# A change to a kernel

A Trainium2 kernel in Tile. Each change is traced through the code before it is run; then its result is given, and at the end why.

## The inputs

From the reference program:

~~~python
D_MODEL = 1024
BATCH = 1
SEQ = 512
DEPTH = 2
GRID_W = 64
CTX_LEN = 256
N_MOD = 9
D_FF = 2816
ALPHA = (2 * DEPTH) ** 0.25
BETA = (8 * DEPTH) ** -0.25
EPS = 1e-6
A_HEADS = 6
A_KV_HEADS = 2
HEAD_DIM = 64
ROPE_THETA = 10000.0
Q_BLOCK = 128
HY_WIDTH = 256
HY_EMB = 33
HY_BANDS = (HY_EMB - 1) // 2
HY_ORDER = 64
HY_TARGET = 1e-2
HY_FAST = 0.3
HY_SLOW = 1.5
C_HEADS = 6
C_Q_LORA = 256
C_KV_LORA = 128
C_NOPE = 64
C_ROPE = 32
C_V = 64
A_WIDTH = A_HEADS * HEAD_DIM
C_WIDTH = C_HEADS * C_V
D_MIX = A_WIDTH + HY_WIDTH + C_WIDTH
A_COLS = (A_HEADS + 2 * A_KV_HEADS) * HEAD_DIM
B_COLS = 3 * HY_WIDTH
C_COLS = C_Q_LORA + C_KV_LORA + C_ROPE
P_IN = A_COLS + B_COLS + C_COLS
kernel_name = "hybrid_parallel_gqa_hyena_mla_block"
~~~

The reference program's inputs, by name, type and shape:

~~~text
x: float32 [1, 512, 1024]
c: float32 [1, 1024]
ctx: float32 [1, 256, 1024]
c_ctx: float32 [1024]
ada_w: float32 [2, 1024, 9216]
ada_b: float32 [2, 9216]
ffn1_w_gu: float32 [2, 1024, 5632]
ffn1_w_down: float32 [2, 2816, 1024]
ffn2_w_gu: float32 [2, 1024, 5632]
ffn2_w_down: float32 [2, 2816, 1024]
ln_g: float32 [2, 3, 1024]
ln_b: float32 [2, 3, 1024]
w_in: float32 [2, 1024, 1824]
w_out: float32 [2, 1024, 1024]
a_q_norm: float32 [2, 64]
a_k_norm: float32 [2, 64]
hy_conv_w: float32 [2, 3, 768]
hy_conv_b: float32 [2, 768]
hy_f_w1: float32 [2, 33, 64]
hy_f_b1: float32 [2, 64]
hy_f_w2: float32 [2, 64, 64]
hy_f_b2: float32 [2, 64]
hy_f_w3: float32 [2, 64, 64]
hy_f_b3: float32 [2, 64]
hy_f_w4: float32 [2, 64, 512]
hy_f_freq: float32 [2, 64]
hy_bias: float32 [2, 256]
mla_q_norm: float32 [2, 256]
mla_kv_norm: float32 [2, 128]
mla_w_uq: float32 [2, 256, 576]
mla_w_ukv: float32 [2, 128, 768]
~~~

## The kernel

This version passes the check below. Parts that the changes do not touch are left out, as marked.

~~~python
import math
from contextlib import ExitStack
import numpy as np
import concourse.bass as bass
import concourse.tile as tile
from concourse import mybir
from concourse._compat import with_exitstack
from concourse.masks import make_identity
F32 = mybir.dt.float32
F32R = mybir.dt.float32r
I32 = mybir.dt.int32
AF = mybir.ActivationFunctionType
ALU = mybir.AluOpType
AX = mybir.AxisListType
PSUM = bass.MemoryType.PSUM
DRAM = bass.MemoryType.DRAM
L = 2
D = 1024
SEQ = 512
CTX = 256
NTOK = SEQ + CTX
NT = NTOK // 128
NLT = SEQ // 128
KT = D // 128
DFF = 2816
NF = DFF // 128
ALPHA = (2 * L) ** 0.25
EPS = 1e-6
PARTS = (6, 6, 4, 6)
MAGIC = 12582912.0
TWO_PI_1 = 6.28125
TWO_PI_2 = 0.0019350051879882812
TWO_PI_3 = 2.0 * math.pi - TWO_PI_1 - TWO_PI_2
U_BUFS = 18
W_BUFS = 12
RAW_BUFS = 3
TMP_BUFS = 4
class Core:
    def __init__(self, ctx, tc, a, out):
        self.tc, self.nc, self.a, self.out = tc, tc.nc, a, out
        pool = lambda name, bufs, **k: ctx.enter_context(tc.tile_pool(name=name, bufs=bufs, **k))
        self.cpool = pool("consts", 1)
        self.lpool = pool("layer", 1)
        self.hpool = pool("hid", 1)
        self.upool = pool("units", U_BUFS)
        self.wpool = pool("weights", W_BUFS)
        self.rpool = pool("raw", RAW_BUFS)
        self.tpool = pool("temps", TMP_BUFS)
        self.spool = pool("small", 8)
        self.dpool = pool("scratch", 1, space=DRAM)
        self.ppool = pool("psum", 4, space=PSUM)
        self.n = 0
        self.flip = 0
        nc = self.nc
        self.H = self.hpool.tile([128, KT, NTOK], F32R, tag="Hhi", name="Hhi")
        self.Hl = self.hpool.tile([128, KT, NTOK], F32R, tag="Hlo", name="Hlo")
        self.ident = self.const([128, 128], "ident")
        make_identity(nc, self.ident)
        self.ones = self.const([128, 128], "ones")
        nc.gpsimd.memset(self.ones, 1.0)
    def nm(self, s):
        self.n += 1
        return f"{s}_{self.n}"
    def const(self, shape, tag, dt=F32, pool=None):
        return (pool or self.cpool).tile(shape, dt, tag=tag, name=self.nm(tag))
    def unit(self, dt=F32):
        return self.upool.tile([128, 1024], dt, tag="u", name=self.nm("u"))
    def tmp(self):
        return self.tpool.tile([128, 1024], F32, tag="t", name=self.nm("t"))
    def small(self, n=32):
        return self.spool.tile([128, 32], F32, tag="s", name=self.nm("s"))[:, :n]
    def ps(self):
        return self.ppool.tile([128, 1024], F32, tag="p", name=self.nm("p"))
    def load(self, dst, src):
        self.nc.sync.dma_start(dst, src)
    def copy(self, out, in_):
        self.flip ^= 1
        if self.flip:
            self.nc.scalar.copy(out, in_)
        else:
            self.nc.vector.tensor_copy(out, in_)
    def weights(self, src, n, after=None):
        nc = self.nc
        raw = self.rpool.tile([128, 1024], F32, tag="r", name=self.nm("raw"))
        self.load(raw[:, :n], src)
        hi = self.wpool.tile([128, 1024], F32R, tag="w", name=self.nm("whi"))
        lo = self.wpool.tile([128, 1024], F32R, tag="w", name=self.nm("wlo"))
        if after is None:
            nc.scalar.copy(hi[:, :n], raw[:, :n])
        else:
            with self.tc.issue_after(after):
                nc.scalar.copy(hi[:, :n], raw[:, :n])
        nc.vector.tensor_tensor(lo[:, :n], raw[:, :n], hi[:, :n].bitcast(F32), ALU.subtract)
        return hi, lo
    def mm3(self, out, sh, sl, mh, ml, first, last):
        mm = self.nc.tensor.matmul
        mm(out, sh, mh, start=first, stop=False)
        mm(out, sh, ml, start=False, stop=False)
        return mm(out, sl, mh, start=False, stop=last)
    def split(self, hi, lo, src, scale=None):
        nc = self.nc
        if scale is None:
            nc.scalar.copy(hi, src)
            nc.vector.tensor_tensor(lo, src, hi.bitcast(F32), ALU.subtract)
        else:
            nc.scalar.activation(hi, src, AF.Copy, scale=scale)
            nc.vector.scalar_tensor_tensor(lo, src, scale, hi.bitcast(F32), ALU.mult, ALU.subtract)
    def rsqrt(self, y, v, t):
        ts, tt = self.nc.vector.tensor_scalar, self.nc.vector.tensor_tensor
        stt = self.nc.vector.scalar_tensor_tensor
        one = v.shape[-1] == 1
        def vyy(t):
            if one:
                stt(t, v, y, y, ALU.mult, ALU.mult)
            else:
                tt(t, v, y, ALU.mult)
                tt(t, t, y, ALU.mult)
# ... lines 118 to 132 left out
    def norm_stats(self, x):
        nc = self.nc
        st = self.small(24)
# ... lines 136 to 142 left out
        return r[:, 1:2], r[:, 3:4]
    def pre(self, l, j, x, kind, rescale=True):
        nc = self.nc
        rstd, nmr = self.norm_stats(x)
        hn = self.tmp()
        nc.scalar.activation(hn, x, AF.Identity, bias=nmr, scale=rstd)
        if rescale:
            nc.gpsimd.tensor_scalar(x, x, ALPHA, None, ALU.mult)
        p = self.ps()
        for k in range(KT):
            nc.tensor.transpose(p[:, 128 * k:128 * k + 128], hn[:, 128 * k:128 * k + 128], self.ident)
        h = self.tmp()
        i = 0 if j < NLT else 1
        sh, sc = self.mcol[l][kind], self.mcol[l][kind + 1]
        for k in range(KT):
            nc.scalar.activation(h[:, 128 * k:128 * k + 128], p[:, 128 * k:128 * k + 128], AF.Identity,
                                 bias=sh[:, k, i:i + 1], scale=sc[:, k, i:i + 1])
        h = h.rearrange("p (k t) -> p k t", k=KT)
        hi, lo = self.H[:, :, 128 * j:128 * j + 128], self.Hl[:, :, 128 * j:128 * j + 128]
        nc.scalar.copy(hi, h)
        nc.vector.tensor_tensor(lo, h, hi.bitcast(F32), ALU.subtract)
    def post(self, j, P, acc, c0, gate, gb):
        nc = self.nc
        t = self.tmp()
        n = D - c0
        nc.vector.tensor_tensor(t[:, :n], acc, gate[:, c0:], ALU.mult)
        nc.gpsimd.tensor_tensor(P[:, c0:], P[:, c0:], t[:, :n], ALU.add)
        rstd, nmr = self.norm_stats(P)
        nc.scalar.activation(P, P, AF.Identity, bias=nmr, scale=rstd)
        nc.gpsimd.tensor_tensor(P, P, gb[0], ALU.mult)
        nc.vector.tensor_tensor(P, P, gb[1], ALU.add)
    def gates(self, l, kind):
        g = []
        for i in range(2 if (l == 0 or kind == 2) else 1):
            t = self.unit()
            self.load(t, self.grow[l][kind][i].partition_broadcast(128))
            g.append(t)
        return g
    def gain(self, l, i):
        g, b = self.unit(), self.unit()
        self.load(g, self.a["ln_g"][l, i].partition_broadcast(128))
        self.load(b, self.a["ln_b"][l, i].partition_broadcast(128))
        return g, b
    def ada_setup(self):
        nc = self.nc
# ... lines 188 to 193 left out
        self.grow = [{k: self.dpool.tile([2, D], F32, tag=f"grow{l}{k}", name=f"grow{l}{k}") for k in (2, 5, 8)}
                     for l in range(L)]
    def ada(self, l, kind, big=False):
        nc = self.nc
        p = self.ps()
        for k in range(KT):
            w = self.unit() if big else self.rpool.tile([128, 1024], F32, tag="r", name=self.nm("adaw"))
            self.load(w, self.a["ada_w"][l, k, :, kind * D:(kind + 1) * D])
            for j in range(4):
                nc.tensor.matmul(p[32 * j:32 * j + 32, 0:256], self.cpad[:, k, :], w[:, 256 * j:256 * j + 256],
                                 start=k == 0, stop=k == KT - 1, tile_position=(0, 32 * j))
        m = self.tmp()
        self.load(m[:, 256:512], self.a["ada_b"][l, kind].unsqueeze(1).broadcast_to([4, 32, 256]))
        nc.vector.tensor_tensor(m[:, 0:256], p[:, 0:256], m[:, 256:512], ALU.add)
        if kind % 3 == 2:
            if kind != 5:
                nc.vector.tensor_scalar(m[:, 0:256], m[:, 0:256], 0.5, None, ALU.mult)
            for j in range(4):
                self.load(self.grow[l][kind][:, 256 * j:256 * j + 256], m[32 * j:32 * j + 2, 0:256])
            return
        q = self.ps()
        for h in range(2):
            nc.tensor.transpose(q[:, 128 * h:128 * h + 128], m[:, 128 * h:128 * h + 128], self.ident)
        src = q[:, 0:256].rearrange("p (h j r) -> p h j r", h=2, j=4)[:, :, :, 0:2]
        dst = self.mcol[l][kind].rearrange("p (j h) i -> p h j i", h=2)
        for h in range(2):
            nc.vector.tensor_scalar(dst[:, h], src[:, h], 1.0 if kind % 3 == 1 else 0.0, None, ALU.add)
    def ffn(self, l, s, ntok, P, fillers=()):
# ... lines 222 to 227 left out
        F = 0
        fillers = list(fillers)
        for pi, n in enumerate(PARTS):
            acts = []
            for f2 in range(0, n, 2):
                aLh, aLl = self.unit(F32R), self.unit(F32R)
                aC = None if lat_only else self.unit(F32R).rearrange("p (f s t) -> p f s t", f=2, s=2)
                wts, pc = [], None
                def lat(f):
                    gu = [self.weights(wgu[l, F + f2 + f, i], 1024) for i in range(2)]
                    wts.append(gu)
# ... lines 239 to 264 left out
            def stat(f, j):
                aLh, aLl, aC = acts[f // 2]
                if j < NLT:
                    c = 512 * (f % 2) + 128 * j
                    return aLh[:, c:c + 128], aLl[:, c:c + 128]
                c = 128 * (j - NLT)
                return aC[:, f % 2, 0, c:c + 128], aC[:, f % 2, 1, c:c + 128]
# ... lines 272 to 310 left out
            F += n
    def act(self, g, u, hi, lo, n):
        nc = self.nc
        t = self.tmp()[:, :n]
        nc.scalar.activation(t, g, AF.Silu)
        nc.vector.tensor_tensor(t, t, u, ALU.mult)
        nc.scalar.copy(hi, t)
        nc.gpsimd.tensor_tensor(lo, t, hi.bitcast(F32), ALU.subtract)
# ... lines 319 to 324 left out
        src, k = x[:33, :n], 33
# ... lines 326 to 384 left out
    def filter_setup(self):
# ... lines 386 to 392 left out
        for l, n in ((0, SEQ), (0, CTX), (1, SEQ)):
            self.spec[l, n] = self.dpool.tile([128, 2, 2 * n], F32, tag=f"spec{l}{n}", name=f"spec{l}{n}")
    def rms(self, ssq, n):
        w = ssq.shape[-1]
        v, y, t = self.small(w), self.small(w), self.small(w)
        self.nc.vector.tensor_scalar(v, ssq, 1.0 / n, EPS, ALU.mult, ALU.add)
        self.rsqrt(y, v, t)
        return y
    def head_norm(self, p, nh, dst):
        nc = self.nc
        sq = self.tmp()[:, :64 * nh]
        nc.scalar.activation(sq, p, AF.Square)
        ss = self.small(nh)
        nc.vector.tensor_reduce(ss, sq.rearrange("p (h d) -> p h d", h=nh), AX.X, ALU.add)
        r = self.rms(ss, 64)
        nc.vector.tensor_tensor(dst.rearrange("p (h d) -> p h d", h=nh), p.rearrange("p (h d) -> p h d", h=nh),
                                r.unsqueeze(2).broadcast_to([128, nh, 64]), ALU.mult)
    def rope(self, dst, src, nh, d, ct, st, t):
        gp = self.nc.gpsimd.tensor_tensor
        h2 = d // 2
        s = src.rearrange("p (h d) -> p h d", h=nh)
        tt = t.rearrange("p (h d) -> p h d", h=nh)
        bc = lambda x, n: x.unsqueeze(1).broadcast_to([128, nh, n])
        gp(tt[:, :, :h2], s[:, :, h2:], bc(st[:, :h2], h2), ALU.mult)
        gp(tt[:, :, h2:], s[:, :, :h2], bc(st[:, h2:], h2), ALU.mult)
        gp(s, s, bc(ct, d), ALU.mult)
        for x in dst:
            gp(x, s, tt, ALU.add)
# ... lines 421 to 432 left out
    def mix_setup(self):
        a = self.a
        self.ropeC = self.const([128, 2, NLT, 32], "ropeC")
        self.load(self.ropeC, a["ropeC"])
    def proj(self, l, name, nu, ku, n, toks, use):
        ws = [self.weights(self.a[name][l, i], ku * n) for i in range(nu)]
        for j in toks:
            p = self.ps()[:, :n]
            for k in range(KT):
                wh, wl = ws[k // ku]
                c = (k % ku) * n
                jj = slice(128 * j, 128 * j + 128)
                self.mm3(p, self.H[:, k, jj], self.Hl[:, k, jj], wh[:, c:c + n], wl[:, c:c + n], k == 0, k == KT - 1)
            use(j, p)
    def mix(self, l, need_ctx):
        nc, a, tc = self.nc, self.a, self.tc
        T = nc.tensor.transpose
        toks = range(NT)
        qtoks = range(NT if need_ctx else NLT)
        nq = len(qtoks)
        streams = ((0, NLT), (NLT, NT)) if need_ctx else ((0, NLT),)
        both = ((0, NLT), (NLT, NT))
        self.rope_tables(l)
        lc = lambda shape, tag, src: (lambda t: (self.load(t, src), t)[1])(self.const(shape, tag, pool=self.lpool))
        convw = lc([128, 6, 4], "convw", a["hy_conv"][l])
        dskip = lc([128, 2], "dskip", a["hy_bias"][l])
        mlag = lc([128, 3], "mlag", a["mla_g"][l])
        kL = [self.unit(F32R) for _ in range(2)]
        kC = self.unit(F32R)
        V = [self.unit() for _ in range(3)]
        Vj = lambda j, c0, c1: V[j // 2][:, 512 * (j % 2) + c0:512 * (j % 2) + c1]
        cT = [self.wpool.tile([128, 1024], F32R, tag="w", name=self.nm("ckv")) for _ in range(2)]
        kR = self.unit(F32R)
        kvt = {}
        def use_kv(j, p):
            t = self.unit()
            kvt[j] = t
            lat = j < NLT
            kn = self.tmp()
            self.head_norm(p[:, 0:128], 2, kn[:, 0:128])
            kd = t[:, 0:256].rearrange("p (h r d) -> p h r d", h=2, r=2)
            if lat:
                self.rope([kd[:, :, r] for r in range(2)], kn[:, 0:128], 2, 64, self.rtab[:, 2, j], self.rtab[:, 3, j],
                          kn[:, 128:256])
            else:
                for r in range(2):
                    nc.gpsimd.tensor_tensor(kd[:, :, r], kn[:, 0:128].rearrange("p (h d) -> p h d", h=2),
                                            self.qkg[:, 2].unsqueeze(1).broadcast_to([128, 2, 64]), ALU.mult)
            nc.scalar.copy(Vj(j, 0, 128), p[:, 128:256])
            ss = self.small(1)
            nc.scalar.activation(kn[:, 256:384], p[:, 256:384], AF.Square, accum_out=ss)
            r = self.rms(ss, 128)
            nc.scalar.activation(t[:, 256:384], p[:, 256:384], AF.Copy, scale=r)
            kr = t[:, 384:480].rearrange("p (r d) -> p r d", r=3)
            if lat:
                nc.scalar.copy(kn[:, 384:416], p[:, 384:416])
                self.rope([kr[:, r:r + 1] for r in range(3)], kn[:, 384:416], 1, 32, self.ropeC[:, 0, j],
                          self.ropeC[:, 1, j], kn[:, 416:448])
            else:
                nc.scalar.copy(kr, p[:, 384:416].unsqueeze(1).broadcast_to([128, 3, 32]))
# ... lines 493 to 527 left out
        QL = [self.unit(F32R) for _ in range(3)]
        QC = [self.unit(F32R) for _ in range(2)] if need_ctx else None
        qst = lambda QL, QC, h, j: (QL[h // 2][:, 512 * (h % 2) + 128 * j:512 * (h % 2) + 128 * j + 128] if j < NLT else
                                    QC[h // 4][:, 256 * (h % 4) + 128 * (j - NLT):256 * (h % 4) + 128 * (j - NLT) + 128])
        def stack(dst, p, odd):
            o = 64 * odd
            src, hi, lo = p[o:o + 64], dst[o:o + 64], dst[64 - o:128 - o]
            nc.scalar.copy(hi, src)
            nc.vector.tensor_tensor(lo, src, hi.bitcast(F32), ALU.subtract)
        for j0, j1 in streams:
            n = 128 * (j1 - j0)
            for hp in range(3):
                p = self.ps()[:, :n]
                for j in range(j0, j1):
                    T(p[:, 128 * (j - j0):128 * (j - j0) + 128], qtj(j)[:, 128 * hp:128 * hp + 128], self.ident)
                for r in range(2):
                    h = 2 * hp + r
                    dst = (QL[h // 2][:, 512 * (h % 2):512 * (h % 2) + 512] if j0 == 0 else
                           QC[h // 4][:, 256 * (h % 4):256 * (h % 4) + 256])
                    stack(dst, p, r)
        cqt = [self.unit() for _ in range((nq + 3) // 4)]
        cqj = lambda j: cqt[j // 4][:, 256 * (j % 4):256 * (j % 4) + 256]
        def use_cq(j, p):
            t, ss = self.tmp(), self.small(1)
            nc.scalar.activation(t[:, :256], p, AF.Square, accum_out=ss)
            r = self.rms(ss, 256)
            nc.scalar.activation(cqj(j), p, AF.Copy, scale=r)
        self.proj(l, "w_cq", 2, 4, 256, qtoks, use_cq)
        cqL = [self.wpool.tile([128, 1024], F32R, tag="w", name=self.nm("cqL")) for _ in range(2)]
        cqC = self.wpool.tile([128, 1024], F32R, tag="w", name=self.nm("cqC")) if need_ctx else None
        cqs = lambda k, j0, j1: ((cqL[0][:, 512 * k + 128 * j0:512 * k + 128 * j1],
                                  cqL[1][:, 512 * k + 128 * j0:512 * k + 128 * j1]) if j0 < NLT else
                                 (cqC[:, 256 * k + 128 * (j0 - NLT):256 * k + 128 * (j1 - NLT)],
                                  cqC[:, 512 + 256 * k + 128 * (j0 - NLT):512 + 256 * k + 128 * (j1 - NLT)]))
        for j0, j1 in streams:
            for k in range(2):
                p = self.ps()[:, :128 * (j1 - j0)]
                for j in range(j0, j1):
                    T(p[:, 128 * (j - j0):128 * (j - j0) + 128], cqj(j)[:, 128 * k:128 * k + 128], self.ident)
                hi, lo = cqs(k, j0, j1)
                self.split(hi, lo, p, mlag[:, k:k + 1])
        hyL = [self.unit() for _ in range(2)]
        hyC = self.unit() if need_ctx else None
        hys = lambda i, s: (hyL[i // 2][:, 512 * (i % 2):512 * (i % 2) + 512] if s == 0 else
                            hyC[:, 256 * i:256 * i + 256])
        for ch in range(2):
# ... lines 574 to 597 left out
        def score_a(S, h, j):
            q = qst(QL, QC, h, j)
            kv = h // 3
            for i in range(2):
                if j < NLT:
                    nc.tensor.matmul(S[:, 0:512], q, kL[i][:, 512 * kv:512 * kv + 512], start=i == 0, stop=i == 1)
                o = 512 if j < NLT else 0
                nc.tensor.matmul(S[:, o:o + 256], q, kC[:, 512 * i + 256 * kv:512 * i + 256 * kv + 256],
                                 start=i == 0, stop=i == 1)
        for hp in range(3):
# ... lines 608 to 613 left out
        for j in toks:
# ... lines 615 to 617 left out
            p = self.ps()[:, :384]
            self.mm3(p, st[0], st[1], uq2[0][:, 512:896], uq2[1][:, 512:896], True, True)
            nc.scalar.copy(Vj(j, 128, 512), p)
        CS = 96 ** -0.5
        qr = [self.unit() for _ in range((nq + 1) // 2)]
        qrj = lambda j: qr[j // 2][:, 512 * (j % 2):512 * (j % 2) + 192]
        for j in qtoks:
            p = self.ps()[:, :192]
            for i in range(2):
                for k in range(2):
                    hi, lo = cqs(k, j, j + 1)
                    nc.tensor.matmul(p, (hi, lo)[i].bitcast(F32), uqr[:, k], start=i + k == 0, stop=i + k == 2)
            if j < NLT:
                t = self.tmp()
                nc.scalar.mul(t[:, 0:192], p, CS)
                self.rope([qrj(j).rearrange("p (h d) -> p h d", h=6)], t[:, 0:192], 6, 32, self.ropeC[:, 0, j],
                          self.ropeC[:, 1, j], t[:, 192:384])
            else:
                nc.scalar.mul(qrj(j), p, CS)
        last = None
        for hp in range(3):
            QN, QR = self.unit(F32R), self.unit(F32R)
            QX = self.unit(F32R) if need_ctx else None
            KN = [self.unit(F32R) for _ in range(2)]
            KX = self.unit(F32R)
            for r in range(2):
                h = 2 * hp + r
                for s, (j0, j1) in enumerate(both):
                    n = 128 * (j1 - j0)
                    p = self.ps()[:, :n]
                    self.mm3(p, uk[0][:, 128 * h:128 * h + 128], uk[1][:, 128 * h:128 * h + 128],
                             cT[s][:, 0:n], cT[s][:, n:2 * n], True, True)
                    if s == 0:
                        self.split(KN[0][:, 512 * r:512 * r + 512], KN[1][:, 512 * r:512 * r + 512], p)
                    else:
                        self.split(KX[:, 256 * r:256 * r + 256], KX[:, 512 + 256 * r:768 + 256 * r], p)
                wq, o = (uq1, 256 * h) if h < 4 else (uq2, 256 * (h - 4))
                for s, (j0, j1) in enumerate(streams):
                    n = 128 * (j1 - j0)
                    p = self.ps()
                    for k in range(2):
                        c = o + 128 * k
                        hi, lo = cqs(k, j0, j1)
                        last = self.mm3(p[:, :n], wq[0][:, c:c + 128], wq[1][:, c:c + 128], hi, lo, k == 0, k == 1)
                    dst = QN[:, 512 * r:512 * r + 512] if s == 0 else QX[:, 256 * r:256 * r + 256]
                    nc.scalar.mul(dst, p[:, :n], CS)
                    nc.vector.scalar_tensor_tensor(dst[64:128], p[64:128, :n], CS, dst[64:128].bitcast(F32),
                                                   ALU.mult, ALU.subtract)
                    for j in range(j0, j1):
                        x = self.small(32)
                        c = 512 + 128 * (j - j0)
                        t3 = self.spool.tile([128, 96], F32, tag="q3", name=self.nm("q3"), bufs=4)
                        nc.gpsimd.tensor_copy(t3.rearrange("p (r d) -> p r d", r=3),
                                              qrj(j)[:, 32 * h:32 * h + 32].unsqueeze(1).broadcast_to([128, 3, 32]))
                        T(p[:96, c:c + 128], t3, self.ident)
                    dst = QR[:96, 512 * r:512 * r + 512] if s == 0 else QX[:96, 512 + 256 * r:768 + 256 * r]
                    nc.scalar.copy(dst, p[:96, 512:512 + n])
                    nc.vector.tensor_tensor(dst[32:64], p[32:64, 512:512 + n], dst[32:64].bitcast(F32), ALU.subtract)
            def score_c(S, h, j):
                r = h % 2
                if j < NLT:
# ... lines 679 to 684 left out
                for i in range(2):
                    if j < NLT:
                        nc.tensor.matmul(S[:, 0:512], qn, KN[i][:, 512 * r:512 * r + 512], start=i == 0, stop=False)
                    nc.tensor.matmul(S[:, o:o + 256], qn, KX[:, 512 * i + 256 * r:512 * i + 256 * r + 256],
                                     start=i == 0, stop=False)
                if j < NLT:
                    nc.tensor.matmul(S[:, 0:512], qr_, kR[:96, 0:512], start=False, stop=True)
                nc.tensor.matmul(S[:, o:o + 256], qr_, kR[:96, 512:768], start=False, stop=True)
            ev = self.attend(score_c, lambda h, j: Vj(j, 128 + 64 * h, 192 + 64 * h), 2 * hp, qtoks, 5 + hp)
            if hp == 1:
                self.after = ev
    def attend(self, score, vals, h0, qtoks, kt):
        nc = self.nc
        o = self.ps()
        for j in qtoks:
            keys = range(NT) if j < NLT else range(NLT, NT)
            n = 128 * len(keys)
            pts = []
            for r in range(2):
                S = self.ps()
                score(S, h0 + r, j)
                st = self.small(3)
                nc.vector.tensor_reduce(st[:, 0:1], S[:, :n], AX.X, ALU.max, negate=True)
                P = self.tmp()
                e = nc.scalar.activation(P[:, :n], S[:, :n], AF.Exp, bias=st[:, 0:1], accum_out=st[:, 1:2])
                nc.vector.reciprocal(st[:, 2:3], st[:, 1:2])
                nc.gpsimd.tensor_scalar(P[:, :n], P[:, :n], st[:, 2:3], None, ALU.mult)
                p = self.ps()
                for i in range(len(keys)):
                    nc.tensor.transpose(p[:, 128 * i:128 * i + 128], P[:, 128 * i:128 * i + 128], self.ident)
                PT = self.tmp()
                self.copy(PT[:, :n], p[:, :n])
                pts.append(PT)
            for i, k in enumerate(keys):
                for r in range(2):
                    nc.tensor.matmul(o[64 * r:64 * r + 64, 128 * j:128 * j + 128], vals(h0 + r, k),
                                     pts[r][:, 128 * i:128 * i + 128], start=i == 0, stop=i == len(keys) - 1,
                                     tile_position=(0, 64 * r))
        n = 128 * len(qtoks)
        self.split(self.H[:, kt, :n], self.Hl[:, kt, :n], o[:, :n])
        return e.ins
    def hyena(self, l, hys, dskip, streams):
        nc, a = self.nc, self.a
        for s, (j0, j1) in enumerate(streams):
            nt = j1 - j0
            n = 128 * nt
            uT = self.unit()
            p = self.ps()
            for j in range(nt):
                for c in range(2):
                    nc.tensor.transpose(p[:, 256 * j + 128 * c:256 * j + 128 * c + 128],
                                        hys(c, s)[:, 128 * j:128 * j + 128], self.ident)
            self.copy(uT[:, :256 * nt], p[:, :256 * nt])
            tb, U = [], []
            r = 1024 // n
            for i in range(2):
                us = []
                for q in range((nt * n + 1023) // 1024):
                    u = self.unit()
                    m = min(r, nt)
                    self.load(u.rearrange("p (m k) -> p m k", k=n)[:, :m],
                              a[f"hy_t{n}"][i, r * q:r * q + m].rearrange("m p k -> p m k"))
                    us.append(u)
                tb.append(us)
            at = lambda i, t, c, w: tb[i][(t * n + c) // 1024][:, (t * n + c) % 1024:(t * n + c) % 1024 + w]
            for i in range(2):
                p = self.ps()
                for k in range(nt):
                    for t in range(nt):
                        nc.tensor.matmul(p[:, 256 * k:256 * k + 256], at(i, t, 128 * k, 128),
                                         uT[:, 256 * t:256 * t + 256], start=t == 0, stop=t == nt - 1)
                U.append(p)
            w = 256 * nt
            G = self.unit(), self.unit()
            for i in range(2):
                self.load(G[i][:, :w], self.spec[l, n][:, i])
            Y = self.unit(), self.unit()
            t = self.tmp()
            tt = nc.vector.tensor_tensor
            tt(Y[0][:, :w], U[0][:, :w], G[0][:, :w], ALU.mult)
            tt(Y[1][:, :w], U[0][:, :w], G[1][:, :w], ALU.mult)
            tt(t[:, :w], U[1][:, :w], G[1][:, :w], ALU.mult)
            nc.gpsimd.tensor_tensor(Y[0][:, :w], Y[0][:, :w], t[:, :w], ALU.subtract)
            t = self.tmp()
            tt(t[:, :w], U[1][:, :w], G[0][:, :w], ALU.mult)
            nc.gpsimd.tensor_tensor(Y[1][:, :w], Y[1][:, :w], t[:, :w], ALU.add)
            for c in range(2):
                p = self.ps()[:, :n]
                for k in range(nt):
                    for i in range(2):
                        nc.tensor.matmul(p, Y[i][:, 256 * k + 128 * c:256 * k + 128 * c + 128], at(i, k, 0, n),
                                         start=k + i == 0, stop=k == nt - 1 and i == 1)
                y = self.tmp()[:, :n]
                nc.vector.scalar_tensor_tensor(y, hys(c, s), dskip[:, c:c + 1], p, ALU.mult, ALU.add)
                nc.gpsimd.tensor_tensor(y, y, hys(2 + c, s), ALU.mult)
                self.split(self.H[:, 3 + c, 128 * j0:128 * j1], self.Hl[:, 3 + c, 128 * j0:128 * j1], y)
    def mix_out(self, l, ntok):
# ... lines 782 to 785 left out
        P = [self.unit() for _ in range(ntok)]
        for j in range(ntok):
            self.load(P[j], self.xs[l][128 * j:128 * j + 128])
            nc.gpsimd.tensor_scalar(P[j], P[j], ALPHA, None, ALU.mult)
        acc = [self.ps() for _ in range(ntok // 2)]
        for kp in range(4):
            wh, wl = self.weights(w[l, kp, 0], 1024, after=self.after)
            for g in range(2):
                k = 2 * kp + g
                for j in range(ntok):
                    jj = slice(128 * j, 128 * j + 128)
                    self.mm3(acc[j // 2][:, 512 * (j % 2):512 * (j % 2) + 512], self.H[:, k, jj], self.Hl[:, k, jj],
                             wh[:, 512 * g:512 * g + 512], wl[:, 512 * g:512 * g + 512], k == 0, k == KT - 1)
        for q in range(ntok // 2):
            t = self.tmp()
            nc.vector.tensor_tensor(t.rearrange("p (j c) -> p j c", j=2), acc[q].rearrange("p (j c) -> p j c", j=2),
                                    gate[0 if 2 * q < NLT else 1][:, 0:512].unsqueeze(1).broadcast_to([128, 2, 512]),
                                    ALU.mult)
            for r in range(2):
                x = P[2 * q + r][:, 0:512]
                nc.gpsimd.tensor_tensor(x, x, t[:, 512 * r:512 * r + 512], ALU.add)
        ws = [self.weights(w[l, kp, 1], 1024, after=self.after) for kp in range(4)]
        for j in range(ntok):
            p = self.ps()[:, :512]
            jj = slice(128 * j, 128 * j + 128)
            for k in range(KT):
                wh, wl = ws[k // 2]
                c = 512 * (k % 2)
                self.mm3(p, self.H[:, k, jj], self.Hl[:, k, jj], wh[:, c:c + 512], wl[:, c:c + 512], k == 0, k == KT - 1)
            self.post(j, P[j], p, 512, gate[0 if j < NLT else 1], gb)
            yield j, P
    def run(self):
        nc = self.nc
        self.ada_setup()
        self.filter_setup()
        self.mix_setup()
        self.xs = [self.dpool.tile([NTOK, D], F32, tag=f"xs{l}", name=f"xs{l}") for l in range(L)]
        for k in (0, 1):
            self.ada(0, k, big=True)
        P = [self.unit() for _ in range(NT)]
        for j in range(NT):
            self.load(P[j], self.a["x_all"][128 * j:128 * j + 128])
            self.pre(0, j, P[j], 0)
        self.ada(0, 2)
        self.filters(0, SEQ, 0)
        self.filters(0, CTX, SEQ)
        self.filters(1, SEQ, 0)
        for l in range(L):
            last = l == L - 1
            fill = [lambda k=k: self.ada(l, k) for k in (3, 4, 5)]
            for j in self.ffn(l, 1, NT, P, fill):
                self.load(self.xs[l][128 * j:128 * j + 128], P[j])
                self.pre(l, j, P[j], 3, rescale=False)
            del P
            self.mix(l, not last)
            for k in (6, 7, 8):
                self.ada(l, k)
            n = NLT if last else NT
            for j, P in self.mix_out(l, n):
                self.pre(l, j, P[j], 6)
            fill = [lambda k=k: self.ada(l + 1, k) for k in (0, 1, 2)] if not last else []
            for j in self.ffn(l, 2, n, P, fill):
                if last:
                    self.load(self.out[128 * j:128 * j + 128], P[j])
                else:
                    self.pre(l + 1, j, P[j], 0)
@with_exitstack
def backbone_kernel(ctx: ExitStack, tc: tile.TileContext, a, out):
    Core(ctx, tc, a, out).run()
def _tables():
    f = np.float32
    def rope(rot):
        rows = SEQ // 64
        row = np.repeat(np.arange(rows, dtype=f), 64)
        col = np.tile(np.arange(64, dtype=f), rows)
        nf = rot // 4
        inv = (f(10000.0) ** (-np.arange(nf, dtype=f) / f(nf))).astype(f)
        ang = np.concatenate([row[:, None] * inv, col[:, None] * inv], -1).astype(f)
        c, s = np.cos(ang).astype(f), np.sin(ang).astype(f)
        t = np.stack([np.concatenate([c, c], -1), np.concatenate([-s, s], -1)])
        return np.ascontiguousarray(t.reshape(2, NLT, 128, rot).transpose(2, 0, 1, 3))
    out = {"ropeA": rope(64), "ropeC": rope(32)}
    z, dec = [], []
    deltas = np.abs(np.linspace(math.log(1e-2) / 1.5, math.log(1e-2) / 0.3, 256, dtype=f))
    for n in (SEQ, CTX):
        t = np.linspace(0.0, 1.0, n, dtype=f)[:, None]
        w = (f(2.0 * math.pi) * np.arange(n, dtype=f)[:, None] / f(n)).astype(f)
        fr = np.linspace(1e-4, 15, 16, dtype=f)[None, :]
        z.append(np.concatenate([t, np.cos(fr * w), -np.sin(fr * w)], -1).astype(f).T)
        dec.append(np.exp(-t * deltas).astype(f).reshape(n // 128, 128, 256))
        k = np.arange(n, dtype=np.float64)
        a1 = np.pi * np.outer(2 * k + 1, 2 * k + 1) / (4 * n)
        a2 = np.pi * np.outer(k, 2 * k + 1) / (2 * n)
        for name, ang in ((f"hy_t{n}", a1), (f"hy_ft{n}", a2)):
            out[name] = np.stack([np.cos(ang), np.sin(ang)]).astype(f).reshape(2, n // 128, 128, n)
    out["hy_z"] = np.concatenate(z, 1)
    out["hy_decay"] = np.concatenate(dec, 0)
    return out
def kernel(**inputs):
# ... lines 885 to 926 left out
    aps = {k: nc.dram_tensor(f"in_{k}", v.shape, mybir.dt.from_np(v.dtype), kind="ExternalInput").ap()
           for k, v in arr.items()}
    out = nc.dram_tensor("out_x", (SEQ, D), F32, kind="ExternalOutput").ap()
# ... lines 930 to 934 left out
~~~

## The check

Each version is built for the chip and then run in the instruction-level simulator with its race detector on. The run must end, and the outputs must be finite and agree with the reference within bounds. A version can fail by a data race, a semaphore race, a deadlock, NaN or inf, wrong values, a read of memory that it has not written, or a refusal by the build. The simulator fills memory that was never written with NaN and refuses most reads of bytes that still belong to an earlier tile. Tile gives a tile its slot at its first write; tiles of one tag take their slots in the order in which the code first writes them, while other ready work may be reordered; a deadlock over slots is found when the kernel is built.

## Change 1, to the kernel above

~~~diff
--- before.py
+++ after.py
@@ -1,3 +1,4 @@
+import heapq
 import math
 from contextlib import ExitStack
 import numpy as np
@@ -35,9 +36,224 @@
 W_BUFS = 12
 RAW_BUFS = 3
 TMP_BUFS = 4
+S_BUFS = 12
+class Recorder:
+    WRITES = ("out", "accum_out")
+    LAT = {"same": 130.0, "cross": 180.0, "dma": 2000.0}
+    def __init__(self, nc):
+        self.nc = nc
+        self.ops = []
+        self.touch = {}
+        self.pools = {}
+        for e in ("tensor", "vector", "scalar", "gpsimd", "sync"):
+            setattr(self, e, _Engine(self, e))
+    def tile(self, pool, shape, dt, tag, name, bufs):
+        t = pool.tile(shape, dt, tag=tag, name=name, bufs=bufs)
+        ap = t[:]
+        self.pools[ap.tensor.name] = (pool.name if hasattr(pool, "name") else id(pool), tag, bufs)
+        return t
+    @staticmethod
+    def region(x):
+        name, pat, off = x.tensor.name, list(x.ap), x.offset
+        if x.space == DRAM:
+            g, quads, rows = 1024, 1, pat
+        else:
+            row = 1
+            for d in x.tensor.shape[1:]:
+                row *= d
+            p0, off = divmod(off, row)
+            g = 512 if x.space == PSUM else 16
+            quads, rows = 0, pat[1:]
+            for q in range(p0 // 32, (p0 + pat[0][1] - 1) // 32 + 1):
+                quads |= 1 << q
+            if x.space == PSUM:
+                quads = 15
+        runs = [off]
+        tail = 1
+        for st, n in sorted((tuple(r) for r in rows), key=lambda r: -abs(r[0])):
+            if st == tail or st <= g and n > 1:
+                tail = max(tail, st * (n - 1) + tail) if st != tail else st * n
+            else:
+                runs = [r + st * i for r in runs for i in range(n if st else 1)]
+        bits = 0
+        for r in runs:
+            a, b = r // g, (r + tail - 1) // g
+            bits |= ((1 << (b - a + 1)) - 1) << a
+        return name, bits, quads
+    def record(self, eng, method, args, kw):
+        reads, writes = [], []
+        for i, x in enumerate(args):
+            if isinstance(x, bass.AP):
+                (writes if i == 0 else reads).append(x)
+        for k, x in kw.items():
+            if isinstance(x, bass.AP):
+                (writes if k in self.WRITES else reads).append(x)
+        if method == "matmul" and not kw.get("start"):
+            reads.append(writes[0])
+        n = len(self.ops)
+        deps = set()
+        tiles = set()
+        for acc, wr in ((reads, False), (writes, True)):
+            for x in acc:
+                name, bits, quads = self.region(x)
+                if x.space == DRAM and str(name).startswith("in_"):
+                    continue
+                tiles.add(name)
+                log = self.touch.setdefault(name, [])
+                keep = []
+                for e in log:
+                    m, w, b, q = e
+                    if (wr or w) and b & bits and q & quads and m != n:
+                        deps.add(m)
+                    if wr and w | True and (b & ~bits) == 0 and (q & ~quads) == 0 and m != n:
+                        continue
+                    keep.append(e)
+                keep.append((n, wr, bits, quads))
+                self.touch[name] = keep
+        self.ops.append((eng, method, args, kw, deps, tiles, self.cost(eng, method, args, kw)))
+    @staticmethod
+    def cost(eng, method, args, kw):
+        out = args[0]
+        n = 1
+        for d in out.shape[1:]:
+            n *= d
+        if eng == "sync":
+            b = 4 * n * out.shape[0]
+            return 60.0 + b / 340.0
+        if eng == "tensor":
+            if method == "transpose":
+                return 110.0
+            f = 4.0 if args[1].dtype == F32 else 1.0
+            if f == 4.0 and args[1].shape[-1] <= 64:
+                f *= args[1].shape[-1] / 128.0
+            if f == 1.0 and n < 256:
+                f = 4.0
+            return 3.0 + f * n / 2.4
+        ins = [x for x in args[1:] if isinstance(x, bass.AP)]
+        psum = any(x.space == PSUM for x in ins)
+        for x in ins:
+            m = 1
+            for d in x.shape[1:]:
+                m *= d
+            n = max(n, m)
+        if eng == "scalar":
+            small = sum(isinstance(kw.get(k), bass.AP) for k in ("bias", "scale", "accum_out"))
+            return (90.0 if not psum else 52.0) + 93.0 * small + 0.833 * n
+        if eng == "gpsimd":
+            return 150.0 + (3.5 if method == "tensor_scalar" else 1.0 if method == "tensor_copy" else 2.2) * n
+        if method == "reciprocal":
+            return 65.0 + 6.3 * n
+        fast = method in ("tensor_scalar", "tensor_copy", "memset") and not psum
+        return 68.0 + (0.52 if fast else 1.04) * n
+    def order(self):
+        ops = self.ops
+        N = len(ops)
+        succ = [[] for _ in range(N)]
+        need = [0] * N
+        for n, op in enumerate(ops):
+            need[n] = len(op[4])
+            for m in op[4]:
+                succ[m].append(n)
+        left, first = {}, {}
+        queue = {}
+        for n, op in enumerate(ops):
+            for t in op[5]:
+                left[t] = left.get(t, 0) + 1
+                if t not in first:
+                    first[t] = n
+                    if t in self.pools:
+                        queue.setdefault(self.pools[t], []).append(t)
+        opens = [[] for _ in range(N)]
+        turn, free, freed = {}, {}, {}
+        for tag, ts in queue.items():
+            if len(ts) > tag[2]:
+                turn[tag] = 0
+                free[tag] = [0.0] * tag[2]
+                for t in ts:
+                    opens[first[t]].append((tag, t))
+        rank = {t: i for ts in queue.values() for i, t in enumerate(ts)}
+        ends = {}
+        ready = [0.0] * N
+        when = {e: 0.0 for e in ("tensor", "vector", "scalar", "gpsimd", "sync")}
+        future = {e: [] for e in when}
+        avail = {e: [] for e in when}
+        parked = {}
+        res = []
+        def offer(n):
+            t0 = ready[n]
+            for tag, t in opens[n]:
+                if turn[tag] != rank[t] or not free[tag]:
+                    parked.setdefault(tag, []).append(n)
+                    return
+                t0 = max(t0, free[tag][0])
+            heapq.heappush(future[ops[n][0]], (t0, n))
+        for n in range(N):
+            if not need[n]:
+                offer(n)
+        while len(res) < N:
+            best = None
+            for e in when:
+                while future[e] and future[e][0][0] <= when[e]:
+                    heapq.heappush(avail[e], heapq.heappop(future[e])[1])
+                if avail[e]:
+                    t0 = when[e]
+                elif future[e]:
+                    t0 = future[e][0][0]
+                else:
+                    continue
+                if best is None or t0 < best[0]:
+                    best = (t0, e)
+            t0, e = best
+            when[e] = t0
+            while future[e] and future[e][0][0] <= t0:
+                heapq.heappush(avail[e], heapq.heappop(future[e])[1])
+            n = heapq.heappop(avail[e])
+            lost = [tag for tag, t in opens[n] if turn[tag] != rank[t] or not free[tag] or free[tag][0] > t0]
+            if lost:
+                offer(n)
+                if not any(n in v for v in parked.values()) and all(free[tag][0] <= t0 for tag, _ in opens[n]):
+                    raise AssertionError("slot")
+                continue
+            wake = []
+            for tag, t in opens[n]:
+                heapq.heappop(free[tag])
+                turn[tag] += 1
+                wake.append(tag)
+            res.append(n)
+            end = t0 + ops[n][6]
+            when[e] = end
+            done = end + (self.LAT["dma"] if e == "sync" else 0.0)
+            for m in succ[n]:
+                lat = 0.0 if e == "tensor" == ops[m][0] else self.LAT["same" if e == ops[m][0] else "cross"]
+                ready[m] = max(ready[m], done + lat)
+                need[m] -= 1
+                if not need[m]:
+                    offer(m)
+            for t in ops[n][5]:
+                left[t] -= 1
+                ends[t] = max(ends.get(t, 0.0), done)
+                if not left[t] and t in self.pools and self.pools[t] in free:
+                    tag = self.pools[t]
+                    heapq.heappush(free[tag], ends[t] + self.LAT["cross"])
+                    wake.append(tag)
+            for tag in wake:
+                for m in parked.pop(tag, ()):
+                    offer(m)
+        self.end = max(when.values())
+        return res
+    def issue(self):
+        for n in self.order():
+            eng, method, args, kw = self.ops[n][:4]
+            getattr(getattr(self.nc, eng), method)(*args, **kw)
+class _Engine:
+    def __init__(self, rec, eng):
+        self._rec, self._eng = rec, eng
+    def __getattr__(self, method):
+        return lambda *a, **k: self._rec.record(self._eng, method, a, k)
 class Core:
     def __init__(self, ctx, tc, a, out):
-        self.tc, self.nc, self.a, self.out = tc, tc.nc, a, out
+        self.tc, self.a, self.out = tc, a, out
+        self.nc = Recorder(tc.nc)
         pool = lambda name, bufs, **k: ctx.enter_context(tc.tile_pool(name=name, bufs=bufs, **k))
         self.cpool = pool("consts", 1)
         self.lpool = pool("layer", 1)
@@ -46,31 +262,30 @@
         self.wpool = pool("weights", W_BUFS)
         self.rpool = pool("raw", RAW_BUFS)
         self.tpool = pool("temps", TMP_BUFS)
-        self.spool = pool("small", 8)
+        self.spool = pool("small", S_BUFS)
         self.dpool = pool("scratch", 1, space=DRAM)
         self.ppool = pool("psum", 4, space=PSUM)
         self.n = 0
         self.flip = 0
-        nc = self.nc
         self.H = self.hpool.tile([128, KT, NTOK], F32R, tag="Hhi", name="Hhi")
         self.Hl = self.hpool.tile([128, KT, NTOK], F32R, tag="Hlo", name="Hlo")
         self.ident = self.const([128, 128], "ident")
-        make_identity(nc, self.ident)
+        make_identity(tc.nc, self.ident)
         self.ones = self.const([128, 128], "ones")
-        nc.gpsimd.memset(self.ones, 1.0)
+        tc.nc.gpsimd.memset(self.ones, 1.0)
     def nm(self, s):
         self.n += 1
         return f"{s}_{self.n}"
     def const(self, shape, tag, dt=F32, pool=None):
-        return (pool or self.cpool).tile(shape, dt, tag=tag, name=self.nm(tag))
+        return self.nc.tile(pool or self.cpool, shape, dt, tag, self.nm(tag), 1)
     def unit(self, dt=F32):
-        return self.upool.tile([128, 1024], dt, tag="u", name=self.nm("u"))
+        return self.nc.tile(self.upool, [128, 1024], dt, "u", self.nm("u"), U_BUFS)
     def tmp(self):
-        return self.tpool.tile([128, 1024], F32, tag="t", name=self.nm("t"))
+        return self.nc.tile(self.tpool, [128, 1024], F32, "t", self.nm("t"), TMP_BUFS)
     def small(self, n=32):
-        return self.spool.tile([128, 32], F32, tag="s", name=self.nm("s"))[:, :n]
+        return self.nc.tile(self.spool, [128, 32], F32, "s", self.nm("s"), S_BUFS)[:, :n]
     def ps(self):
-        return self.ppool.tile([128, 1024], F32, tag="p", name=self.nm("p"))
+        return self.nc.tile(self.ppool, [128, 1024], F32, "p", self.nm("p"), 4)
     def load(self, dst, src):
         self.nc.sync.dma_start(dst, src)
     def copy(self, out, in_):
@@ -79,24 +294,20 @@
             self.nc.scalar.copy(out, in_)
         else:
             self.nc.vector.tensor_copy(out, in_)
-    def weights(self, src, n, after=None):
-        nc = self.nc
-        raw = self.rpool.tile([128, 1024], F32, tag="r", name=self.nm("raw"))
+    def weights(self, src, n):
+        nc = self.nc
+        raw = self.nc.tile(self.rpool, [128, 1024], F32, "r", self.nm("raw"), RAW_BUFS)
         self.load(raw[:, :n], src)
-        hi = self.wpool.tile([128, 1024], F32R, tag="w", name=self.nm("whi"))
-        lo = self.wpool.tile([128, 1024], F32R, tag="w", name=self.nm("wlo"))
-        if after is None:
-            nc.scalar.copy(hi[:, :n], raw[:, :n])
-        else:
-            with self.tc.issue_after(after):
-                nc.scalar.copy(hi[:, :n], raw[:, :n])
+        hi = self.nc.tile(self.wpool, [128, 1024], F32R, "w", self.nm("whi"), W_BUFS)
+        lo = self.nc.tile(self.wpool, [128, 1024], F32R, "w", self.nm("wlo"), W_BUFS)
+        nc.scalar.copy(hi[:, :n], raw[:, :n])
         nc.vector.tensor_tensor(lo[:, :n], raw[:, :n], hi[:, :n].bitcast(F32), ALU.subtract)
         return hi, lo
     def mm3(self, out, sh, sl, mh, ml, first, last):
         mm = self.nc.tensor.matmul
         mm(out, sh, mh, start=first, stop=False)
         mm(out, sh, ml, start=False, stop=False)
-        return mm(out, sl, mh, start=False, stop=last)
+        mm(out, sl, mh, start=False, stop=last)
     def split(self, hi, lo, src, scale=None):
         nc = self.nc
         if scale is None:
@@ -197,7 +408,7 @@
         nc = self.nc
         p = self.ps()
         for k in range(KT):
-            w = self.unit() if big else self.rpool.tile([128, 1024], F32, tag="r", name=self.nm("adaw"))
+            w = self.unit() if big else self.nc.tile(self.rpool, [128, 1024], F32, "r", self.nm("adaw"), RAW_BUFS)
             self.load(w, self.a["ada_w"][l, k, :, kind * D:(kind + 1) * D])
             for j in range(4):
                 nc.tensor.matmul(p[32 * j:32 * j + 32, 0:256], self.cpad[:, k, :], w[:, 256 * j:256 * j + 256],
@@ -461,7 +672,7 @@
         kC = self.unit(F32R)
         V = [self.unit() for _ in range(3)]
         Vj = lambda j, c0, c1: V[j // 2][:, 512 * (j % 2) + c0:512 * (j % 2) + c1]
-        cT = [self.wpool.tile([128, 1024], F32R, tag="w", name=self.nm("ckv")) for _ in range(2)]
+        cT = [self.nc.tile(self.wpool, [128, 1024], F32R, "w", self.nm("ckv"), W_BUFS) for _ in range(2)]
         kR = self.unit(F32R)
         kvt = {}
         def use_kv(j, p):
@@ -553,8 +764,8 @@
             r = self.rms(ss, 256)
             nc.scalar.activation(cqj(j), p, AF.Copy, scale=r)
         self.proj(l, "w_cq", 2, 4, 256, qtoks, use_cq)
-        cqL = [self.wpool.tile([128, 1024], F32R, tag="w", name=self.nm("cqL")) for _ in range(2)]
-        cqC = self.wpool.tile([128, 1024], F32R, tag="w", name=self.nm("cqC")) if need_ctx else None
+        cqL = [self.nc.tile(self.wpool, [128, 1024], F32R, "w", self.nm("cqL"), W_BUFS) for _ in range(2)]
+        cqC = self.nc.tile(self.wpool, [128, 1024], F32R, "w", self.nm("cqC"), W_BUFS) if need_ctx else None
         cqs = lambda k, j0, j1: ((cqL[0][:, 512 * k + 128 * j0:512 * k + 128 * j1],
                                   cqL[1][:, 512 * k + 128 * j0:512 * k + 128 * j1]) if j0 < NLT else
                                  (cqC[:, 256 * k + 128 * (j0 - NLT):256 * k + 128 * (j1 - NLT)],
@@ -634,7 +845,6 @@
                           self.ropeC[:, 1, j], t[:, 192:384])
             else:
                 nc.scalar.mul(qrj(j), p, CS)
-        last = None
         for hp in range(3):
             QN, QR = self.unit(F32R), self.unit(F32R)
             QX = self.unit(F32R) if need_ctx else None
@@ -658,15 +868,14 @@
                     for k in range(2):
                         c = o + 128 * k
                         hi, lo = cqs(k, j0, j1)
-                        last = self.mm3(p[:, :n], wq[0][:, c:c + 128], wq[1][:, c:c + 128], hi, lo, k == 0, k == 1)
+                        self.mm3(p[:, :n], wq[0][:, c:c + 128], wq[1][:, c:c + 128], hi, lo, k == 0, k == 1)
                     dst = QN[:, 512 * r:512 * r + 512] if s == 0 else QX[:, 256 * r:256 * r + 256]
                     nc.scalar.mul(dst, p[:, :n], CS)
                     nc.vector.scalar_tensor_tensor(dst[64:128], p[64:128, :n], CS, dst[64:128].bitcast(F32),
                                                    ALU.mult, ALU.subtract)
                     for j in range(j0, j1):
-                        x = self.small(32)
                         c = 512 + 128 * (j - j0)
-                        t3 = self.spool.tile([128, 96], F32, tag="q3", name=self.nm("q3"), bufs=4)
+                        t3 = self.nc.tile(self.spool, [128, 96], F32, "q3", self.nm("q3"), 4)
                         nc.gpsimd.tensor_copy(t3.rearrange("p (r d) -> p r d", r=3),
                                               qrj(j)[:, 32 * h:32 * h + 32].unsqueeze(1).broadcast_to([128, 3, 32]))
                         T(p[:96, c:c + 128], t3, self.ident)
@@ -690,9 +899,7 @@
                 if j < NLT:
                     nc.tensor.matmul(S[:, 0:512], qr_, kR[:96, 0:512], start=False, stop=True)
                 nc.tensor.matmul(S[:, o:o + 256], qr_, kR[:96, 512:768], start=False, stop=True)
-            ev = self.attend(score_c, lambda h, j: Vj(j, 128 + 64 * h, 192 + 64 * h), 2 * hp, qtoks, 5 + hp)
-            if hp == 1:
-                self.after = ev
+            self.attend(score_c, lambda h, j: Vj(j, 128 + 64 * h, 192 + 64 * h), 2 * hp, qtoks, 5 + hp)
     def attend(self, score, vals, h0, qtoks, kt):
         nc = self.nc
         o = self.ps()
@@ -706,7 +913,7 @@
                 st = self.small(3)
                 nc.vector.tensor_reduce(st[:, 0:1], S[:, :n], AX.X, ALU.max, negate=True)
                 P = self.tmp()
-                e = nc.scalar.activation(P[:, :n], S[:, :n], AF.Exp, bias=st[:, 0:1], accum_out=st[:, 1:2])
+                nc.scalar.activation(P[:, :n], S[:, :n], AF.Exp, bias=st[:, 0:1], accum_out=st[:, 1:2])
                 nc.vector.reciprocal(st[:, 2:3], st[:, 1:2])
                 nc.gpsimd.tensor_scalar(P[:, :n], P[:, :n], st[:, 2:3], None, ALU.mult)
                 p = self.ps()
@@ -722,7 +929,6 @@
                                      tile_position=(0, 64 * r))
         n = 128 * len(qtoks)
         self.split(self.H[:, kt, :n], self.Hl[:, kt, :n], o[:, :n])
-        return e.ins
     def hyena(self, l, hys, dskip, streams):
         nc, a = self.nc, self.a
         for s, (j0, j1) in enumerate(streams):
@@ -789,7 +995,7 @@
             nc.gpsimd.tensor_scalar(P[j], P[j], ALPHA, None, ALU.mult)
         acc = [self.ps() for _ in range(ntok // 2)]
         for kp in range(4):
-            wh, wl = self.weights(w[l, kp, 0], 1024, after=self.after)
+            wh, wl = self.weights(w[l, kp, 0], 1024)
             for g in range(2):
                 k = 2 * kp + g
                 for j in range(ntok):
@@ -804,7 +1010,7 @@
             for r in range(2):
                 x = P[2 * q + r][:, 0:512]
                 nc.gpsimd.tensor_tensor(x, x, t[:, 512 * r:512 * r + 512], ALU.add)
-        ws = [self.weights(w[l, kp, 1], 1024, after=self.after) for kp in range(4)]
+        ws = [self.weights(w[l, kp, 1], 1024) for kp in range(4)]
         for j in range(ntok):
             p = self.ps()[:, :512]
             jj = slice(128 * j, 128 * j + 128)
@@ -851,7 +1057,10 @@
                     self.pre(l + 1, j, P[j], 0)
 @with_exitstack
 def backbone_kernel(ctx: ExitStack, tc: tile.TileContext, a, out):
-    Core(ctx, tc, a, out).run()
+    core = Core(ctx, tc, a, out)
+    core.run()
+    with tc.manual_schedule():
+        core.nc.issue()
 def _tables():
     f = np.float32
     def rope(rot):
~~~

### Trace

1. The diff, hunk by hunk.
- `import heapq`.
- `S_BUFS = 12`, and a `Recorder` with one `_Engine` per engine name. Calls are logged by `record`, sorted by `order`, and emitted by `issue`.
- `Core.__init__`: `self.nc` becomes the Recorder. The "s" pool goes from 8 to 12 slots. Identity and ones are still built on `tc.nc`.
- `const`, `unit`, `tmp`, `small`, `ps`: tiles come from `Recorder.tile`, which stores (pool, tag, bufs).
- `weights` loses `after`; `mm3` returns nothing.
- `ada`, `cT`, `cqL`, `cqC`, `t3`: the same tags, "r", "w" and "q3", through the Recorder.
- `mix`: `last`, the unused `x = self.small(32)` and `self.after` go. `attend` returns nothing.
- `mix_out`: `after=` dropped.
- `backbone_kernel`: `core.run()` records, then `core.nc.issue()` runs inside `tc.manual_schedule()`.

2. Does any use of a removed name remain? `self.after` was set in `mix` and read twice in `mix_out`; all three are gone. `return e.ins` and `ev` go together. `last` in `mix` was only assigned. The dropped `issue_after` was an ordering hint on ScalarE; the data order raw→hi→lo still comes from the tiles themselves. `x` was never written, so it took no slot. Closed.

3. Does `region` cover every byte? Take `uT[:, 256*t:256*t+256]` in SBUF, with t=3: row 1024, `off` 768, g=16. The sole free dim is step 1, count 256, so `st == tail` gives tail 256 and granules 48..63. For a strided view such as `kd[:, :, r]`, dims (128,2),(1,64): 128>16, so the runs become off and off+128, then tail is 64. Both blocks are marked. For PSUM, g=512; a step of 128 with count 4 gives tail 385, then the unit step adds 127, making 512, the true span. A zero step leaves tail unchanged. Negative steps are not printed anywhere. Rounding only enlarges regions. Closed by `bits |= ((1 << (b - a + 1)) - 1) << a`.

4. Does bitcast from F32R to F32 upset `divmod(off, row)`? Both types are four bytes, so offsets and row length keep their unit. Closed.

5. Can the log lose a dependency? A new write deletes an entry when `(b & ~bits) == 0` and the quadrants are covered. Such an entry overlaps the write, so `deps.add(m)` has already run for it. A later toucher depends on the new write, which depends on the deleted op. Reads delete nothing. An op that reads and writes one tile (`activation(P, P, ...)`) is guarded by `m != n`. First trip: load P is the first op on its tile; `activation(hn, x)` gets a dep on it; the rescale of x gets deps on the load and that read. Closed.

6. Do operands reach the log? The test is `isinstance(x, bass.AP)`, and several calls pass a whole tile unsliced, for example `nc.scalar.activation(hn, x, ...)`. If a tile were not an AP, these edges would vanish and the order would be wrong. `Recorder.tile` takes `t[:]` only for the name and returns `t`. The printed code uses tiles as access patterns throughout (`h.rearrange`, `self.unit(F32R).rearrange`, `gate[:, c0:]`). Whether the type is the same is builder behaviour and is not settled by the lines; it stays a residual risk, and no fault is assumed.

7. Can reordering interleave accumulation groups in a bank? The Trainium skill's PSUM page says a `first_mm` matmul clears bits over the whole 2 KiB bank on the quadrants written, so two open groups there would corrupt sums. `region` uses g=512 fp32, exactly one bank, and `quads = 15`. Every matmul writes, so each matmul stays in recorded order with every other touch of its bank. In `ada`, the four column tiles share bank 0: k=0 j=0..3, then k=1, up to k=7 j=3, all chained. In `hyena`, k=0 (columns 0..255) and k=1 (256..511) share bank 0 and stay sequential; k=2 is in bank 1. In `attend`, `o[64*r:...]` at j=0..3 falls in bank 0 and keeps its order. Closed.

8. Do DRAM tiles keep write before read? `grow` is written in four column blocks: offset 256j, dims (1024,2),(1,256), with g=1024. Step 1024 passes `st <= g`, tail becomes 1025 and then 1280; for j=3, elements 768..2047 mark granules 0 and 1. The later `partition_broadcast` of row i marks granule i, so it depends on all four. `xs` blocks at 128j·1024 mark 128 granules each, read back with the same range. Names beginning `in_` are skipped, and those are only inputs. Closed.

9. Can the emitted order deadlock on slots? `order` lets an op open a tile only when `turn[tag]` equals its rank and `free[tag]` holds a time not later than t0. A slot is returned only when `left[t]` is zero, meaning every access has already been put into `res`. For "t" with 4 slots: ranks 0..3 take the four times; rank 4 finds `free` empty, is parked, and is woken by the push when a tile ends. A middle tile does the same, and the last tiles leave free entries over. In the emitted list every predecessor's last access therefore precedes the new first write, so Tile never waits on a later instruction. Closed.

10. Can `order` itself stall, leaving `best` as None? The lowest unissued op has all deps issued and its turn reached, since earlier-ranked tiles open at earlier ops. Only a slot held by tiles with later uses could block it, and other engines may still run those uses if ready. Could one op open two tiles of one tag? Printed openers such as `accum_out=ss` with `t` use tags "t" and "s"; the Exp opens P only, as `st` was opened by the reduce. `norm_stats` and others are left out. The "lost" path re-offers with a later time, so its assertion is not met. No stall is found in the printed lines.

11. Reads before writes: the identity and ones are emitted on `tc.nc` before `issue`, so their readers come later. `m[:, 0:256]`, `t3`, `qrj(j)` all have recorded writers preceding reads.

12. All `tile()` calls now precede the recorded instructions. Slots are taken at the first write, and `turn` keeps code order per tag, so this does not raise demand. Space: four more small slots of 128 bytes, 512 bytes per partition, a small growth.

13. Operand legality: engine and method are passed through unchanged; the GpSimd ops still take SBUF operands. Reordering adds no PSUM access by GpSimd or DMA, and Tile still generates the semaphores from the emitted order. The Trainium skill's VectorE page warns that a same-engine read-after-write needs a semaphore; nothing here switches Tile's tracking off in printed code.

14. Weighing: no fault follows from the printed lines. The riskiest new access is an accumulating matmul moved among others in its bank, closed by `g = 512 if x.space == PSUM else 16` with `quads = 15`. Residual risks are the AP test of step 6 and unseen helpers. The forecast is a pass.

Verdict before the run: it passes the check (chance of passing: 75 in 100).

### Result

The version deadlocked.

~~~text
DeadlockException: Deadlock detected!
Tile p_110_211 (needed by I-4037, InstMatmult from kernel.py::247) is waiting for a slot of tag 'p' of pool 'psum' (bufs=4); all of that tag's slots are held by p_105_206, p_198_299, p_206_307, p_208_309.
If the tiles on a line above must be live at the same time, raise bufs= for their tag or give some of them another tag.
  line 1139, in kernel: with tile.TileContext(nc) as tc:
~~~

## Trying a fix

The message says that `p_110_211`, needed by I-4037, finds all four slots of tag `p` held by `p_105_206`, `p_198_299`, `p_206_307` and `p_208_309`. Three holders have higher name numbers, so they were likely opened out of turn. Change 1's `order` hangs the turn and slot test only on `opens[first[t]]`, the first recorded access. In `pre`, transposes k=0..3 write bank 0 and k=4..7 write bank 1. `region` makes the banks disjoint, so k=4 has no dependency on k=0. While k=0 is parked for a slot, k=4 is ready and issues ungated; Tile then assigns a slot at that write. Step 9 tested the opener alone. A repair must put every access after its tile's opener. `record` is the common place: it also covers `h`'s eight activations, `t[:, 384:480]` and the other tags.

~~~diff
--- before.py
+++ after.py
@@ -45,4 +45,5 @@
         self.ops = []
         self.touch = {}
+        self.head = {}
         self.pools = {}
         for e in ("tensor", "vector", "scalar", "gpsimd", "sync"):
@@ -111,4 +112,8 @@
                 keep.append((n, wr, bits, quads))
                 self.touch[name] = keep
+        for t in tiles:
+            m = self.head.setdefault(t, n)
+            if m != n:
+                deps.add(m)
         self.ops.append((eng, method, args, kw, deps, tiles, self.cost(eng, method, args, kw)))
     @staticmethod
~~~

Each later access now depends on the op that holds the turn and slot test, so the emitted first writes follow the ranks and no access takes a slot unseen. All new edges point backwards in recorded order, so they form no cycle, and no memory is added. The remaining risk is that `order` finds no ready op, or that left-out lines or the manual schedule hide a second fault. A pass is the likelier result. Chance of passing: 77 in 100.

The patched version passed the check.

The run confirms that ordering every access behind its tile's first recorded op removes the deadlock for this check; the patched version was not run on a chip. It does not show which op ran ahead. The patch cures the fault. The try's "A repair must put every access after its tile's opener" asks for more than is needed: a slot is taken at the first write, so it is enough to order a tile's other writes behind the opener, since its reads already follow the writes that they read. The patch also orders more than the slots need: `self.head` ties accesses of `ident`, `H` and DRAM tiles, which compete for no slot. `order`, where crowded tags are known, could add the edges for those tags alone.

## Why change 1 failed

The deciding rule is the stated one that Tile gives a tile its slot at its first write, here the first in the emitted list. The gate in `order` therefore has to stand at that write, and the edges drawn from `b & bits and q & quads` do not ensure it.

Before the change the same two-bank tiles went through Tile's own scheduling, where one tag's first writes follow code order.

On a chip. The build stops while the instructions are being ordered, so no program exists and nothing reaches a chip.

On a chip. The build stops while the instructions are being ordered, so no program exists and nothing reaches a chip.

The trace in hindsight. Step 9 went wrong: "In the emitted list every predecessor's last access therefore precedes the new first write". It tried ranks on tag "t" but never asked what a non-opening op checks. In `offer`, `for tag, t in opens[n]:` is an empty loop for such an op.

Step 7 had already seen the missing edge: k=0 and k=1 in bank 0, "k=2 is in bank 1". It used that for accumulation only. `score_a` shows it too, with `S[:, 0:512]` and `S[:, o:o + 256]` at o=512.

Step 12's "`turn` keeps code order per tag" repeats the error: `turn` orders openers, not first writes. Step 5's claim holds for overlapping data, but says nothing of slot order. Step 10 looked for a stall inside `order`; the stall came later, in Tile. Step 14's "no fault follows from the printed lines" is false as well: the gate, the region test and the two-bank tiles are all printed. The patched version leaves the gate in place and makes step 9's assumption true by an edge to each opener.

To carry over. Where a change orders instructions itself and gates a tile's slot at one recorded op, check that every other write of that tile comes after that op, directly or through other ops, if its tag has more tiles than slots. Edges from overlapping regions alone leave writes to a disjoint part, such as a tile's second PSUM bank, free to come first.
